# A change to a kernel

A Trainium2 kernel in raw Bass. Each change is traced through the code before it is run; then its result is given, and at the end why.

## The inputs

From the reference program:

~~~python
D_MODEL = 1024
BATCH = 1
SEQ = 256
DEPTH = 1
DEC_BATCH = 8
DEC_SEQ = 8
PAST_LEN = 1024
PAGE_SIZE = 128
GLA_HEADS = 4
GLA_DK = D_MODEL // 2 // GLA_HEADS
GLA_DV = D_MODEL // GLA_HEADS
GLA_LOWRANK = 16
GLA_GATE_NORM = 16.0
GLA_CHUNK = 16
MOBA_HEADS = 8
MOBA_HD = 64
MOBA_BLOCK = 256
MOBA_TOPK = 3
MOBA_QCHUNK = 16
ROPE_THETA = 10000.0
N_EXPERTS = 32
TOP_K = 4
D_FF = D_MODEL
SWIGLU_LIMIT = 7.0
SWIGLU_ALPHA = 1.702
MOE_BLOCK = 128
EPS = 1e-6
GLA_KW = GLA_HEADS * GLA_DK
GLA_VW = GLA_HEADS * GLA_DV
MOBA_W = MOBA_HEADS * MOBA_HD
IN_SPLITS = (GLA_KW, GLA_KW, GLA_VW, GLA_VW, GLA_LOWRANK, MOBA_W, MOBA_W, MOBA_W, D_MODEL, D_MODEL)
IN_WIDTH = 2 * GLA_KW + 2 * GLA_VW + GLA_LOWRANK + 3 * MOBA_W + 2 * D_MODEL
kernel_name = 'hybrid_gla_moba_moe_decode_step'
_drawn_inputs = setup_inputs
def setup_inputs(seed: int = 0) -> dict:
    key = jax.random.key(seed)
    ks = jax.random.split(key, 32)
    n_pages = PAST_LEN // PAGE_SIZE
    n_used = DEC_BATCH * n_pages
    n_pool = n_used + (n_used + 3) // 4
    def nrm(k, shape, scale):
        return jax.random.normal(k, shape, jnp.float32) * scale
    D = D_MODEL
    return {
        'x_prompt': nrm(ks[0], (BATCH, SEQ, D), 1.0),
        'x_sample': nrm(ks[1], (DEC_BATCH, DEC_SEQ, D), 1.0),
        'cache_k': nrm(ks[2], (DEPTH, n_pool, PAGE_SIZE, MOBA_HEADS, MOBA_HD), 1.0),
        'cache_v': nrm(ks[3], (DEPTH, n_pool, PAGE_SIZE, MOBA_HEADS, MOBA_HD), 1.0),
        'state_gla': nrm(ks[4], (DEPTH, DEC_BATCH, GLA_HEADS, GLA_DK, GLA_DV), 1.0),
        'page_table': jax.random.permutation(ks[5], n_pool)[:n_used].reshape(DEC_BATCH, n_pages).astype(jnp.int32),
        'c_prompt': nrm(ks[6], (BATCH, D), 1.0),
        'c_sample': nrm(ks[7], (DEC_BATCH, D), 1.0),
        'w_ada': nrm(ks[8], (DEPTH, D, 6 * D), D ** -0.5),
        'b_ada': nrm(ks[9], (DEPTH, 6 * D), 0.01),
        'g_norm1': 1.0 + nrm(ks[10], (DEPTH, D), 0.02),
        'w_in': nrm(ks[11], (DEPTH, D, IN_WIDTH), D ** -0.5),
        'w_gla_a2': nrm(ks[12], (DEPTH, GLA_LOWRANK, GLA_KW), GLA_LOWRANK ** -0.5),
        'b_gla_a2': nrm(ks[13], (DEPTH, GLA_KW), 0.1),
        'g_gla_head': 1.0 + nrm(ks[14], (DEPTH, GLA_DV), 0.02),
        'w_proj_gla': nrm(ks[15], (DEPTH, GLA_VW, D), GLA_VW ** -0.5),
        'w_proj_moba': nrm(ks[16], (DEPTH, MOBA_W, D), MOBA_W ** -0.5),
        'w_out': nrm(ks[17], (DEPTH, D, D), D ** -0.5),
        'g_norm2': 1.0 + nrm(ks[18], (DEPTH, D), 0.02),
        'w_router': nrm(ks[19], (DEPTH, D, N_EXPERTS), D ** -0.5),
        'b_router': nrm(ks[20], (DEPTH, N_EXPERTS), 0.01),
        'w_gate_up': nrm(ks[21], (DEPTH, N_EXPERTS, D, 2 * D_FF), D ** -0.5),
        'b_gate_up': nrm(ks[22], (DEPTH, N_EXPERTS, 2 * D_FF), 0.01),
        'w_down': nrm(ks[23], (DEPTH, N_EXPERTS, D_FF, D), D_FF ** -0.5),
        'b_down': nrm(ks[24], (DEPTH, N_EXPERTS, D), 0.01),
        'g_final': 1.0 + nrm(ks[25], (D,), 0.02),
    }
def setup_inputs(seed=0):
    import zlib
    import numpy as np
    out = dict(_drawn_inputs(seed))
    spreads = {}
    factors = {'g_norm1': 2.721,
     'g_gla_head': 3.607,
     'b_gate_up': 38.225,
     'b_down': 55.177,
     'g_final': 7.639,
     'g_norm2': 3.526,
     'b_router': 6.247}
    for name, (base, spread) in spreads.items():
        noise = np.random.default_rng([zlib.crc32(name.encode()), seed]).standard_normal(out[name].shape)
        drawn = base * np.exp(spread * noise) if base else spread * noise
        out[name] = __import__('jax').numpy.asarray(drawn.astype(out[name].dtype))
    for name, factor in factors.items():
        out[name] = (out[name] * factor).astype(out[name].dtype)
    return out
~~~

## The kernel

This version passes the check below. Parts that the changes do not touch are left out, as marked.

~~~python
from contextlib import ExitStack
import concourse.bass as bass
from concourse import mybir
F32 = mybir.dt.float32
I32 = mybir.dt.int32
U32 = mybir.dt.uint32
ACT = mybir.ActivationFunctionType
ALU = mybir.AluOpType
AX = mybir.AxisListType.X
P = 128
D = 1024
KD = D // P
NP_TOK, NB, LS = 256, 8, 8
NS_TOK = NB * LS
T = NP_TOK + NS_TOK
# ... lines 16 to 18 left out
MH, HD = 8, 64
PAIRS = MH // 2
PAGE, NPAGES = 128, 8
BLOCK = 256
NBLK = PAGE * NPAGES // BLOCK
# ... lines 24 to 36 left out
SLOT = 4096
RING = 6
PRE = 4
# ... lines 40 to 50 left out
def constants():
# ... lines 52 to 58 left out
    for j, w in enumerate(LEVELS):
# ... lines 60 to 65 left out
    for b in range(NB):
# ... lines 67 to 69 left out
    for t, (t0, n) in enumerate(TILES):
# ... lines 71 to 85 left out
class Steps:
    def __init__(self, engine, sem):
        self.engine, self.sem, self.fixed, self.local, self.loop, self.per = engine, sem, 0, 0, None, 0
    def link(self, ins):
        ins.then_inc(self.sem, 1)
        self.local += 1
        done = self.fixed + self.local
        self.engine.wait_ge(self.sem, done if self.loop is None else self.loop * self.per + done)
    def enter(self, loop, per):
        self.fixed, self.local, self.loop, self.per = self.fixed + self.local, 0, loop, per
    def leave(self, times):
        assert self.local == self.per, (self.local, self.per)
        self.fixed, self.local, self.loop = self.fixed + times * self.per, 0, None
def decoder_layer(nc, x_prompt, x_sample, cache_k, cache_v, state_gla, page_table, c_prompt, c_sample,
                  w_ada, b_ada, g_norm1, w_in, w_gla_a2, b_gla_a2, g_gla_head, w_proj_gla, w_proj_moba,
                  w_out, g_norm2, w_router, b_router, w_gate_up, b_gate_up, w_down, b_down, g_final, consts,
                  y_prompt, y_sample, k_prompt, v_prompt, gla_prompt, k_sample, v_sample, gla_sample):
    with ExitStack() as ctx:
        def sb(name, shape, dt=F32):
            return ctx.enter_context(nc.sbuf_tensor(name, shape, dt))
        def sem(name):
            return ctx.enter_context(nc.semaphore(name))
        h2_rows = nc.dram_tensor("h2_rows", [T, D], F32, kind="Internal").ap()
        ring = sb("ring", [P, RING, SLOT])
        mem = sb("mem", [P, NMEM])
        late = ring[:, PRE:RING, :].rearrange("p a b -> p (a b)")
        def part(base, at, *dims):
            n = 1
            for d in dims:
                n *= d
            v = base[:, at:at + n]
            if len(dims) == 2:
                v = v.rearrange("p (a b) -> p a b", b=dims[1])
            if len(dims) == 3:
                v = v.rearrange("p (a b c) -> p a b c", b=dims[1], c=dims[2])
            return v
        cst = mem[:, 0:NCST]
        def const(name):
            a, n = CST[name]
            return mem[:, a:a + n]
        ident, ones = const("ident"), const("ones")
        o = NCST
        xT = part(mem, o, KD, T)
        hT = part(mem, o + 2560, KD, T)
        grT = part(mem, o + 5120, KD, T)
# ... lines 131 to 137 stand in the diff
        oTg = part(mem, o + 10752, KD, T)
        mqT = part(mem, o + 13312, PAIRS, T)
        mkT = part(mem, o + 14592, PAIRS, T)
        mv_tok = part(mem, o + 15872, 3, MH * HD)
        g0 = o + 17408
        state = part(mem, g0, GH, DV)
        o_tok = part(mem, g0 + 1024, D)
        q32, k32, q64, k64 = (part(mem, g0 + 3072 + 1024 * j, GH, NP_TOK) for j in range(4))
        q128 = part(mem, g0 + 2048, GH, NP_TOK)
        k128 = part(late, 5120, GH, NP_TOK)
        k_tok = part(late, 6144, 2, GH * DK)
        raw = part(mem, g0 + 3072, MH * HD)
        km = part(mem, g0 + 3072, 2, 8, DK)
        qm = part(late, 5120, 2, 8, NS_TOK)
# ... lines 152 to 156 left out
        kTs = part(mem, g0, PAIRS, PAGE * NPAGES)
# ... lines 158 to 160 left out
        qs = part(mem, g0 + 6336, PAIRS, 32)
# ... lines 162 to 247 left out
        ptab = sb("ptab", [P, NB * NPAGES], I32)
        ps = ctx.enter_context(nc.psum_tensor("ps", [P, 8, 512], F32))
        land = [sem(f"land{i}") for i in range(RING)]
        slot_used = sem("slot_used")
        s0_used = sem("s0_used")
        cst_in, vec_in, c_in, x_in_s, wsm_in, pt_in = (sem(n) for n in ("cst_in", "vec_in", "c_in", "x_land", "wsm_in", "pt_in"))
        dve_step, act_step, eps_sb = sem("dve_step"), sem("act_step"), sem("eps_sb")
        vecT_ps, vecT_sb, c_exp, c_silu, cT_ps, cT_sb = (sem(n) for n in ("vecT_ps", "vecT_sb", "c_exp", "c_silu", "cT_ps", "cT_sb"))
        xT_ps, xT_sb, sq_sb, ss_ps = (sem(n) for n in ("xT_ps", "xT_sb", "sq_sb", "ss_ps"))
        ada_ps, mod_rows, modT_ps, mod_done = (sem(n) for n in ("ada_ps", "mod_rows", "modT_ps", "mod_done"))
        hp_sb, h_done, hs_done, rms_sb = sem("hp_sb"), sem("h_done"), sem("hs_done"), sem("rms_sb")
        fm_ps, fm_sb, gr_sb, tm_ps, tm_sb = (sem(n) for n in ("fm_ps", "fm_sb", "gr_sb", "tm_ps", "tm_sb"))
        gla_d, gla_a, q128_sb = sem("gla_d"), sem("gla_a"), sem("q128_sb")
        kt_ps, kt_sb, km_sb, qm_sb, att_ps, att_sb, d_ps, s_new, o_part = (
            sem(n) for n in ("kt_ps", "kt_sb", "km_sb", "qm_sb", "att_ps", "att_sb", "d_ps", "s_new", "o_part"))
        o_sq, o_norm, ot_ps, ot_sb = (sem(n) for n in ("o_sq", "o_norm", "ot_ps", "ot_sb"))
        ms_ps, ms_max, ms_exp, mt_ps, mt_sb, mo_ps, mo_sb, mot_ps, mot_sb = (
            sem(n) for n in ("ms_ps", "ms_max", "ms_exp", "mt_ps", "mt_sb", "mo_ps", "mo_sb", "mot_ps", "mot_sb"))
        q_sb, kt2_ps, kt2_sb, cs_ps, cs_max, cs_exp, cp_ps, cp_a, cp_d, co_ps, co_sb, cot_ps, cot_sb = (
            sem(n) for n in ("q_sb", "kt2_ps", "kt2_sb", "cs_ps", "cs_max", "cs_exp", "cp_ps", "cp_a", "cp_d",
                             "co_ps", "co_sb", "cot_ps", "cot_sb"))
        pj_ps, pj_sb, sq2_sb, ss2_ps, rt_ps, h2t_ps, h2t_sb, h2_out = (
            sem(n) for n in ("pj_ps", "pj_sb", "sq2_sb", "ss2_ps", "rt_ps", "h2t_ps", "h2t_sb", "h2_out"))
        asg_in, lgf_ps, lgf_sb, picked, rank_ps, hot_sb, slots_ps, g_max, g_exp, ix_done, route_done = (
            sem(n) for n in ("asg_in", "lgf_ps", "lgf_sb", "picked", "rank_ps", "hot_sb", "slots_ps", "g_max", "g_exp",
                             "ix_done", "route_done"))
        v_land = [sem("v_land0"), sem("v_land1")]
        x_land = [sem("xg_land0"), sem("xg_land1")]
        b_land = [sem("b_land0"), sem("b_land1")]
        ix_sb, xe_ps, xe_sb, glu_sb, sig_sb, act_sb, at_ps, at_sb, y_sb = (
            sem(n) for n in ("ix_sb", "xe_ps", "xe_sb", "glu_sb", "sig_sb", "act_sb", "at_ps", "at_sb", "y_sb"))
        dve_moe, zero_sb, gfin_in, gate_x_sb, hot2_sb, gsl_ps, gsl_sb = (
            sem(n) for n in ("dve_moe", "zero_sb", "gfin_in", "gate_x_sb", "hot2_sb", "gsl_ps", "gsl_sb"))
# ... lines 281 to 299 stand in the diff
        for n in range(N_PRE):
            pages = N_CACHE <= n < N_PROJ
            if pages and (n - N_CACHE) % 2:
                continue
            total[n % PRE] += 16 * (NPAGES if pages else 1)
            landed[n] = total[n % PRE]
        land0 = total + [0, 0]
        used = {}
        for n, (g, q) in ada_of.items():
            used[n] = (ada_ps, 4 * g + q + 1)
        for j in range(4):
            used[N_BA + j] = (fm_ps, 33 + 4 * j)
        used[N_GQ], used[N_GK] = (fm_ps, 5), (fm_ps, 9)
        for c in range(5):
            used[N_TM[c]] = (tm_ps, 3 * c + 3)
        used[N_GR[0]], used[N_GR[1]] = (fm_ps, 17), (fm_ps, 21)
        for half in range(2):
# ... lines 317 to 323 stand in the diff
        def wait_item(eng, n):
            eng.wait_ge(land[n % PRE], landed[n])
        k_pages = cache_k[0].rearrange("n s h d -> n s (h d)")
        v_pages = cache_v[0].rearrange("n s h d -> n s (h d)")
        block = ctx.enter_context(nc.Block())
        @block.sync
        def _(sp):
            sp.dma_start(cst, consts).then_inc(cst_in, 16)
            sp.dma_start(craw[0:1, :], c_prompt).then_inc(c_in, 16)
            sp.dma_start(craw[1:9, :], c_sample).then_inc(c_in, 16)
            for vec, at, n in ((b_ada, V_BADA, 48), (g_norm1, V_G1, 8), (g_norm2, V_G2, 8), (b_gla_a2, V_BA2, 4), (g_gla_head, V_GH, 2)):
                sp.dma_start(vraw[at:at + n, :], vec[0].rearrange("(a b) -> a b", b=P)).then_inc(vec_in, 16)
            sp.dma_start(x_tok[:, 0:2, :], x_prompt[0].rearrange("(a p) d -> p a d", p=P)).then_inc(x_in_s, 16)
# ... lines 337 to 342 left out
            def load(n):
                if n >= PRE:
                    sp.wait_ge(*used[n - PRE])
                if n in w2d:
                    w, c0 = w2d[n]
                    sp.dma_start(item(n), w[:, c0:c0 + 512].rearrange("(k p) n -> p k n", p=P)).then_inc(land[n % PRE], 16)
                elif n in ada_of:
                    g, q = ada_of[n]
                    sp.dma_start(ring[:, n % PRE, :].rearrange("p (k n) -> p k n", k=2),
                                 w_ada[0, 2 * P * q:2 * P * (q + 1), 2048 * g:2048 * (g + 1)].rearrange("(k p) n -> p k n", p=P)).then_inc(land[n % PRE], 16)
                elif n in (N_S0, N_S0 + 1):
                    b = 4 * (n - N_S0)
                    sp.dma_start(ring[:, n % PRE, :].rearrange("p (b n) -> p b n", n=DV),
                                 state_gla[0, b:b + 4].rearrange("b h k v -> k (b h) v")).then_inc(land[n % PRE], 16)
                else:
                    sp.dma_start(ring[:, n % PRE, :].rearrange("p (k n) -> p k n", n=D),
                                 w_proj_moba[0].rearrange("(k p) n -> p k n", p=P)).then_inc(land[n % PRE], 16)
# ... lines 360 to 364 left out
            load(N_S0 - 1)
            sp.wait_ge(tm_sb, 15)
            sp.dma_start(v_prompt[0, 0].rearrange("(a p) h d -> p a (h d)", p=P), mv_tok[:, 0:2, :]).then_inc(v_out, 16)
            sp.dma_start(v_sample[0].rearrange("b l h d -> (b l) (h d)"), mv_tok[0:64, 2, :]).then_inc(v_out, 16)
            for n in range(N_S0, N_S0 + PRE):
                load(n)
            sp.wait_ge(s_new, 2 * GH)
            sp.dma_start(gla_prompt[0, 0].rearrange("h k v -> k h v"), state).then_inc(gs_out, 16)
            for half in range(2):
                sp.wait_ge(s_new, 2 * GH + 8 * GH)
                n = N_S0 + half
                sp.dma_start(gla_sample[0, 4 * half:4 * half + 4].rearrange("b h k v -> k (b h) v"),
                             ring[:, n % PRE, :].rearrange("p (b n) -> p b n", n=DV)).then_inc(s0_used, 16)
# ... lines 378 to 383 stand in the diff
                for j in range(NPAGES):
                    page = sp.value_load(ptab[0:1, bass.ds(b * NPAGES + j, 1)], min_val=0, max_val=cache_k.shape[1] - 1)
                    sp.dma_start(item(n)[:, j, :], k_pages[bass.ds(page, 1)].rearrange("o s n -> s (o n)")).then_inc(land[n % PRE], 16)
            for b in range(2):
                sp.wait_ge(*used[N_CACHE + 2 * b - PRE])
                key_pages(b, b)
            with sp.Fori(1, NB // 2) as i:
                for par in range(2):
                    b = i * 2 + par
                    sp.wait_ge(kt2_ps, b * 8 - 8)
                    sp.sem_inc(turns, 1)
                    key_pages(b, par)
            for n in range(N_PROJ, N_PRE):
                load(n)
            def expert_slot(e, s):
                if s < PRE:
                    sp.dma_start(ring[:, s, :].rearrange("p (k n) -> p k n", k=2),
                                 w_gate_up[0, bass.ds(e, 1), 2 * P * s:2 * P * (s + 1), :].rearrange("o (k p) n -> p (o k) n", p=P)).then_inc(land[s], 16)
                else:
                    k = s - PRE
                    sp.dma_start(ring[:, s, :].rearrange("p (k n) -> p k n", k=4),
                                 w_down[0, bass.ds(e, 1), 4 * P * k:4 * P * (k + 1), :].rearrange("o (k p) n -> p (o k) n", p=P)).then_inc(land[s], 16)
# ... lines 406 to 414 stand in the diff
                sp.wait_ge(h2t_sb, 2 * t + 2)
                sp.dma_start(h2_rows[t0:t0 + n, :], h2_tok[0:n, t, :]).then_inc(h2_out, 16)
            sp.wait_ge(hs_done, 2)
            sp.wait_ge(h_done, 2 * KD)
            expert_slot(0, PRE)
            expert_slot(0, PRE + 1)
            sp.wait_ge(zero_sb, 2)
            expert_bias(0, 0)
            expert_bias(1, 1)
            def expert_loads(e):
                for s in range(RING):
                    sp.wait_ge(slot_used, e * RING + (s + 1 - RING))
                    expert_slot(e, s)
            expert_loads(1)
            with sp.Fori(1, NE // 2) as i:
# ... lines 430 to 436 left out
            with sp.If(n_extra > 0):
                with sp.Fori(0, NX) as i:
                    with sp.If(i < n_extra):
# ... lines 440 to 442 left out
                        for s in range(RING):
                            expert_slot(e, s)
# ... lines 445 to 457 left out
        def _(pe):
# ... lines 459 to 465 left out
            for k in range(KD):
                if k >= 3:
                    pe.wait_ge(xT_sb, k - 2)
                for t, (t0, n) in enumerate(TILES):
# ... lines 470 to 479 left out
            def ada(g, q):
# ... lines 481 to 485 left out
                w = ring[:, N_ADA[g][q] % PRE, :].rearrange("p (k n) -> p k n", k=2)
# ... lines 487 to 511 left out
            def fm_item(n0, it):
                wait_item(pe, it)
                for m in range(4):
                    fm(n0 + m, item(it)[:, :, m * P:(m + 1) * P])
# ... lines 516 to 524 left out
            for c in range(5):
                wait_item(pe, N_TM[c])
                for t, (t0, n) in enumerate(TILES):
# ... lines 528 to 548 left out
            for j in range(8):
                which, p = divmod(j, 4)
                fm_free(21 + j)
                for t, (t0, n) in enumerate(TILES):
                    last = tr(ps[:, (21 + j) % 3, t0:t0 + n], rot[0:n, which, t, p * P:(p + 1) * P], n)
# ... lines 554 to 559 left out
            for t, (t0, n) in enumerate(TILES):
# ... lines 561 to 563 left out
            def att_scores(u):
# ... lines 565 to 568 left out
                for j, (kk, qq) in enumerate(((ekT, eqT), (elT, e0T), (k32, q32), (k64, q64))):
# ... lines 570 to 586 left out
            def o_transposes(t):
                n = TILES[t][1]
                pe.wait_ge(o_norm, GH * (t + 1))
                if t:
                    pe.wait_ge(ot_sb, t)
# ... lines 592 to 602 left out
            for h in range(GH):
# ... lines 604 to 617 left out
                def delta(c):
                    pe.wait_ge(s_new, max(2 * GH, x0 + c - 2))
                    if h == 0 and c == 2:
                        pe.wait_ge(ot_sb, 2)
# ... lines 622 to 624 left out
                for c in range(8):
                    prior = ring[:, (N_S0 + c // 4) % PRE, ((c % 4) * GH + h) * DV:((c % 4) * GH + h + 1) * DV]
# ... lines 627 to 631 left out
            pe.wait_ge(ot_sb, 3)
            def gate_job(n):
                it, m = N_BA + (n - 29) // 4, (n - 29) % 4
                wait_item(pe, it)
                if n >= 31:
                    pe.wait_ge(fm_sb, n - 1)
                for k in range(KD):
                    last = mm(ps[:, n % 2, 0:T], item(it)[:, k, m * P:(m + 1) * P], hT[:, k, :], start=k == 0, stop=k == KD - 1)
                last.then_inc(fm_ps, 1)
            def prompt_scores(h):
# ... lines 642 to 644 left out
                bank = 2 + h % 2
                mm(ps[:, bank, 0:128], mqT[q0:q0 + HD, p, 0:128], mkT[q0:q0 + HD, p, 0:128], start=True, stop=True)
                mm(ps[:, bank, 128:384], mqT[q0:q0 + HD, p, 128:256], mkT[q0:q0 + HD, p, 0:256], start=True, stop=True).then_inc(ms_ps, 1)
# ... lines 648 to 654 left out
            def prompt_values(h):
# ... lines 656 to 658 left out
                bank, hs = 6 + h % 2, slice(h * HD, (h + 1) * HD)
                mm(ps[:, bank, 0:HD], ptp[:, h % 2, 0:P], mv_tok[:, 0, hs], start=True, stop=True)
                mm(ps[:, bank, HD:2 * HD], ptp[:, h % 2, P:2 * P], mv_tok[:, 0, hs], start=True, stop=False)
                mm(ps[:, bank, HD:2 * HD], ptp[:, h % 2, 2 * P:3 * P], mv_tok[:, 1, hs], start=False, stop=True).then_inc(mo_ps, 1)
# ... lines 663 to 670 left out
            pe.wait_ge(mo_sb, MH)
            for p in range(PAIRS):
                for t in range(2):
                    last = tr(ps[:, 4 + p // 2, (p % 2) * 256 + t * P:(p % 2) * 256 + (t + 1) * P], om_tok[:, t, p * P:(p + 1) * P])
            last.then_inc(mot_ps, 1)
            pe.wait_ge(mot_sb, 2)
            pe.wait_ge(fm_sb, 45)
            def probs_copied(n):
                pe.wait_ge(cp_a, n)
                pe.wait_ge(cp_d, n)
            def cache_keys(b, half, par):
                nk = N_CACHE + 2 * par
                pe.wait_ge(land[nk % PRE], half * (16 * NPAGES) + landed[nk])
                for jj in range(2 * PAIRS):
# ... lines 685 to 690 stand in the diff
            def cache_scores(b):
                pe.wait_ge(kt2_sb, b * 8 + 8)
                pe.wait_ge(q_sb, b + 1)
                for f in range(2):
                    for p in range(PAIRS):
                        mm(ps[32 * p:32 * p + 32, 4 + f, :], qs[:, p, :], kTs[:, p, 512 * f:512 * f + 512], start=True, stop=True)
                for p in range(PAIRS):
                    last = mm(ps[32 * p:32 * p + 32, 6, 0:NS_TOK], qs[:, p, :], mkT[:, p, NP_TOK:T], start=True, stop=True)
                last.then_inc(cs_ps, 1)
            def cache_probs(b, keys_before):
                pe.wait_ge(kt2_sb, keys_before)
                pe.wait_ge(cs_exp, b + 1)
                for j in range(NPAGES):
                    last = tr(ps[:, j // 4, (j % 4) * P:(j % 4 + 1) * P], pex[:, j * P:(j + 1) * P])
                last = tr(ps[0:NS_TOK, 2, 0:P], pex[:, PAGE * NPAGES:])
                last.then_inc(cp_ps, 1)
            def cache_values(b, half, par):
                nv = N_CACHE + 2 * par + 1
                pe.wait_ge(v_land[par], (half + 1) * (16 * NPAGES))
                for j in range(NPAGES + 1):
                    for p in range(PAIRS):
                        if j < NPAGES:
                            last = mm(ps[32 * p:32 * p + 32, 7, 0:P], pts[:, j, 32 * p:32 * p + 32], item(nv)[:, j, p * P:(p + 1) * P],
                                      start=j == 0, stop=False)
                        else:
                            last = mm(ps[32 * p:32 * p + 32, 7, 0:P], pto[:, 32 * p:32 * p + 32],
                                      mv_tok[:, 2, p * P:(p + 1) * P], start=False, stop=True)
                last.then_inc(co_ps, 1)
            def cache_out(b):
                pe.wait_ge(co_sb, b + 1)
                tr(ps[:, 7, 0:P], osm).then_inc(cot_ps, 1)
            def square_sum(k):
                pe.wait_ge(sq2_sb, k + 1)
                last = mm(ps[:, 4, 0:T], ones, sq[:, k, :], start=k == 0, stop=k == KD - 1)
                if k == KD - 1:
# ... lines 726 to 743 stand in the diff
            cache_scores(0)
            cache_keys(1, 0, 1)
# ... lines 746 to 774 stand in the diff
            square_sum(6)
            square_sum(7)
            pe.wait_ge(hs_done, 2)
            for a in range(2):
                for j in range(4):
                    pe.wait_ge(h_done, KD + 4 * a + j + 1)
                    last = mm(ps[32 * j:32 * j + 32, 5, 0:T], w_rt[:, 4 * a + j, :], hT[:, 4 * a + j, :], start=a == 0, stop=a == 1)
            last.then_inc(lgf_ps, 1)
            pe.wait_ge(lgf_sb, 1)
            for t, (t0, n) in enumerate(TILES):
                last = mm(ps[0:n, 6, NE * t:NE * t + NE], lg_f[:, t0:t0 + n], const("stack"), start=True, stop=True)
            last.then_inc(rt_ps, 1)
            for t, (t0, n) in enumerate(TILES):
# ... lines 788 to 820 left out
            def xe_transposes(par, gathered):
                pe.wait_ge(x_land[par], gathered)
                pe.sem_inc(turns, 1)
# ... lines 824 to 831 left out
            def gate_up(par, n, weights):
                pe.wait_ge(xe_sb, n + 1)
                for s in range(PRE):
                    pe.wait_ge(land[s], weights + land0[s])
                    w = ring[:, s, :].rearrange("p (k n) -> p k n", k=2)
# ... lines 837 to 841 left out
            def down(par, n, weights, copied):
# ... lines 843 to 850 left out
                for s in range(2):
                    pe.wait_ge(land[PRE + s], weights)
                    w = ring[:, PRE + s, :].rearrange("p (k n) -> p k n", k=4)
# ... lines 854 to 857 left out
            def combine(par, t, bank, done):
                t0, n = TILES[t]
                for f in range(2):
                    rows = slice(64 * f, 64 * f + 64)
                    last = mm(ps[0:n, bank + f, :], spread[par][rows, t0:t0 + n], y_out[par][rows, :], start=True, stop=True)
                last.then_inc(done, 1)
            def expert(par, n, turn):
# ... lines 865 to 872 left out
                pe.sem_inc(turns, 1)
# ... lines 874 to 900 left out
            with pe.Fori(0, NE // 2 - 2) as i:
# ... lines 902 to 915 left out
            with pe.If(n_extra > 0):
                with pe.Fori(0, NX) as i:
                    with pe.If(i < n_extra):
# ... lines 919 to 930 left out
                        pe.sem_inc(turns, 1)
# ... lines 932 to 940 left out
        def _(act):
# ... lines 942 to 956 left out
            for n in range(13):
                act.wait_ge(fm_ps, n + 1)
                bank = ps[:, n % 3, 0:T]
                if n == 0:
                    a.copy(gaT[0:16, :], bank[0:16, :]).then_inc(fm_sb, 1)
                elif n < 5:
                    a.copy(gqT[:, n - 1, :], bank).then_inc(fm_sb, 1)
                elif n < 9:
                    a.copy(gkT[:, n - 5, :], bank).then_inc(fm_sb, 1)
                else:
                    h = n - 9
                    a.activation(elT[:, h, :], bank, ACT.Identity, bias=vT[:, V_BA2 + h:V_BA2 + h + 1]).then_inc(fm_sb, 1)
# ... lines 969 to 982 left out
            for n in range(21, 29):
                act.wait_ge(fm_ps, n + 1)
                which, p = divmod(n - 21, 4)
                a.copy((mqT, mkT)[which][:, p, :], ps[:, n % 3, 0:T]).then_inc(fm_sb, 1)
# ... lines 987 to 989 left out
            for t, (t0, n) in enumerate(TILES):
# ... lines 991 to 1002 left out
            for h in range(MH):
# ... lines 1004 to 1010 left out
                for t, (c0, c1) in enumerate(((0, P), (P, 3 * P))):
                    last = a.activation(e[:, c0:c1], x[:, c0:c1], ACT.Exp, scale=HD ** -0.5, bias=colB[:, 2 * (h % 2) + t:2 * (h % 2) + t + 1],
# ... lines 1013 to 1020 left out
            for f in range(2):
                a.copy(oTm[:, 2 * f:2 * f + 2, 0:NP_TOK], ps[:, 4 + f, :].rearrange("p (a b) -> p a b", b=NP_TOK)).then_inc(mot_sb, 1)
            def cache_keys(b):
                for jj in range(8):
                    act.wait_ge(kt2_ps, b * 8 + jj + 1)
                    f = jj % 2
                    a.copy(kTs[:, jj // 2, 512 * f:512 * f + 512], ps[:, jj % 4, :]).then_inc(kt2_sb, 1)
            def cache_exp(b):
                act.wait_ge(cs_max, b + 1)
                for j in range(NBLK + 1):
                    c0, c1 = (BLOCK * j, BLOCK * (j + 1)) if j < NBLK else (PAGE * NPAGES, PAGE * NPAGES + NS_TOK)
                    src = ps[:, 4 + j // 2, (j % 2) * BLOCK:(j % 2 + 1) * BLOCK] if j < NBLK else tmp[:, 0:NS_TOK]
                    last = a.activation(pex[:, c0:c1], src, ACT.Exp, scale=HD ** -0.5, bias=colB[:, j:j + 1], accum_out=colC[:, j:j + 1])
# ... lines 1034 to 1038 left out
            with act.Fori(0, NB - 1) as b:
                cache_keys(b + 1)
                cache_exp(b)
            cache_exp(NB - 1)
# ... lines 1043 to 1053 left out
            for t, (t0, n) in enumerate(TILES):
# ... lines 1055 to 1078 left out
            with act.Fori(0, NE // 2 - 1) as i:
# ... lines 1080 to 1091 left out
            with act.If(n_extra > 0):
                with act.Fori(0, NX) as i:
# ... lines 1094 to 1099 left out
            for t in range(3):
                n = TILES[t][1]
                act.wait_ge(x3_sb[t], 1)
                a.activation(ring[0:n, 3 + t, 0:D], x_res[0:n, t, :], ACT.Square, accum_out=ssq[0:n, t:t + 1]).then_inc(rms3_sb[t], 1)
# ... lines 1104 to 1106 left out
        def _(dve):
            v = nc.vector
            st = Steps(dve, dve_step)
            link = st.link
# ... lines 1111 to 1127 left out
            def modulation(g):
# ... lines 1129 to 1132 left out
                for j in range(4):
                    src = ps[:, 7, :].rearrange("p (c r) -> p c r", c=4)[:, :, 32 * j:32 * j + 9]
                    add = vT[:, V_BADA + 16 * g + 4 * j:V_BADA + 16 * g + 4 * j + 4, None].to_broadcast([P, 4, 9])
                    last = v.tensor_tensor(modT[:, 2 * g + j // 2, 4 * (j % 2):4 * (j % 2) + 4, :], src, add, ALU.add)
# ... lines 1137 to 1139 left out
            def modulated(shift):
                hs = hT[:, :, NP_TOK:T].rearrange("p k (b l) -> p k b l", l=LS)
                link(v.tensor_tensor(hT[:, :, NP_TOK:T], xT[:, :, NP_TOK:T], rstd[:, None, NP_TOK:T].to_broadcast([P, KD, NS_TOK]), ALU.mult))
                link(v.tensor_tensor(hs, hs, s1[:, :, 1:9, None].to_broadcast([P, KD, NB, LS]), ALU.mult))
                v.tensor_tensor(hs, hs, modT[:, shift, :, 1:9, None].to_broadcast([P, KD, NB, LS]), ALU.add).then_inc(hs_done, 1)
# ... lines 1145 to 1150 left out
            def chunks(x, which):
                if which == 0:
# ... lines 1153 to 1160 left out
            def level(w, q, k, e, q2, k2):
                for src, dst, mine, other in ((q, q2, 1, 0), (k, k2, 0, 1)):
                    if dst is None:
                        continue
                    for h in range(GH):
                        x, y = (z[:, h, 0:NP_TOK].rearrange("p (c a l) -> p a c l", a=2, l=w) for z in (src, dst))
# ... lines 1167 to 1212 left out
            for n in range(15):
# ... lines 1214 to 1216 left out
                bank = ps[0:rows, 3 + t, :]
                if t == 2:
# ... lines 1219 to 1221 left out
                    if c in (2, 3):
                        link(last)
                        bank = raw[0:rows, :]
                    else:
                        last.then_inc(tm_sb, 1)
                elif c < 2:
                    v.tensor_copy(v_tok[0:rows, t, 512 * c:512 * c + 512], bank).then_inc(tm_sb, 1)
                elif c == 4:
                    v.tensor_copy(mv_tok[0:rows, t, :], bank).then_inc(tm_sb, 1)
                if 2 <= c < 4:
                    x = bank.rearrange("p (h a d) -> p h a d", a=2, d=HD // 2)
# ... lines 1233 to 1279 left out
            def gated(t):
                t0, n = TILES[t]
                dve.wait_ge(ot_ps, t + 1)
                for f in range(2):
                    for j in range(2):
                        src = ps[:, 2 if f else 7, 0:4 * n].rearrange("p (h j n) -> p j h n", j=2, n=n)[:, j]
                        gr = grT[:, 4 * f:4 * f + 4, t0:t0 + n].rearrange("p (h j) n -> p j h n", j=2)[:, j]
                        to = oTg[:, 4 * f:4 * f + 4, t0:t0 + n].rearrange("p (h j) n -> p j h n", j=2)[:, j]
                        last = v.scalar_tensor_tensor(to, src, vT[:, V_GH + j:V_GH + j + 1], gr, ALU.mult, ALU.mult)
                last.then_inc(ot_sb, 1)
# ... lines 1290 to 1312 left out
            for h in range(GH):
# ... lines 1314 to 1321 left out
                for c in range(8):
# ... lines 1323 to 1328 left out
                    s0 = ring[:, (N_S0 + c // 4) % PRE, ((c % 4) * GH + h) * DV:((c % 4) * GH + h + 1) * DV]
# ... lines 1330 to 1355 left out
            def queries(b):
                for hh in range(2):
                    rows = slice(64 * hh, 64 * hh + 64)
                    last = v.tensor_copy(qs[rows, :, 8 * hh:8 * hh + 8], mqT[rows, :, bass.ds(b * LS + NP_TOK, LS)])
                last.then_inc(q_sb, 1)
            def cache_max(b):
                dve.wait_ge(cs_ps, b + 1)
                sc = ps[:, 4:6, :].rearrange("p a (b c) -> p a b c", c=BLOCK)
                gsum4 = colA[:, 0:4]
                v.tensor_reduce(gsum4.rearrange("p (a b) -> p a b", b=2), sc, AX, ALU.add)
                v.tensor_reduce(colD[:, 0:4].rearrange("p (a b) -> p a b", b=2), sc, AX, ALU.max)
                link(v.tensor_tensor(tmp[:, 0:NS_TOK], ps[:, 6, 0:NS_TOK], const("own")[:, bass.ds(b * NS_TOK, NS_TOK)], ALU.add))
                v.tensor_reduce(colD[:, 4:5], tmp[:, 0:NS_TOK], AX, ALU.max)
                mine = gsum4[:, :, None].to_broadcast([P, 4, 4])
                other = gsum4[:, None, :].to_broadcast([P, 4, 4])
                w = tmp[:, 64:80].rearrange("p (a b) -> p a b", b=4)
                w2 = tmp[:, 80:96].rearrange("p (a b) -> p a b", b=4)
                tri = const("tri").rearrange("p (a b) -> p a b", b=4)
                v.tensor_tensor(w, other, mine, ALU.is_gt)
                link(v.tensor_tensor(w2, other, mine, ALU.is_equal))
                link(v.tensor_tensor(w2, w2, tri, ALU.mult))
                link(v.tensor_tensor(w, w, w2, ALU.add))
                link(v.tensor_reduce(colA[:, 4:8], w, AX, ALU.add))
                link(v.tensor_scalar(colA[:, 8:12], colA[:, 4:8], 3.0, NEG, ALU.is_ge, ALU.mult))
                link(v.tensor_tensor(colD[:, 0:4], colD[:, 0:4], colA[:, 8:12], ALU.add))
                link(v.tensor_reduce(colD[:, 5:6], colD[:, 0:5], AX, ALU.max))
                link(v.tensor_scalar(colB[:, 4:5], colD[:, 5:6], -HD ** -0.5, None, ALU.mult))
                v.tensor_scalar(colB[:, 0:4], colA[:, 8:12], colB[:, 4:5], None, ALU.add).then_inc(cs_max, 1)
            def cache_probs(b):
                dve.wait_ge(cs_exp, b + 1)
                link(v.tensor_reduce(colD[:, 8:9], colC[:, 0:5], AX, ALU.add))
                link(v.reciprocal(colD[:, 9:10], colD[:, 8:9]))
                dve.wait_ge(cp_ps, b + 1)
                v.tensor_copy(pts[:, 4:8, :], ps[:, 1, :].rearrange("p (a b) -> p a b", b=P)).then_inc(cp_d, 1)
            def cache_scale(b):
                dve.wait_ge(co_ps, b + 1)
                v.tensor_scalar(osm, ps[:, 7, 0:P], colD[:, 9:10], None, ALU.mult).then_inc(co_sb, 1)
            def cache_out(b):
                dve.wait_ge(cot_ps, b + 1)
                for hh in range(2):
                    rows = slice(64 * hh, 64 * hh + 64)
                    src = ps[rows, 7, 0:P].rearrange("p (a r) -> p a r", r=32)[:, :, 8 * hh:8 * hh + 8]
                    last = v.tensor_copy(oTm[rows, :, bass.ds(b * LS + NP_TOK, LS)], src)
                last.then_inc(cot_sb, 1)
# ... lines 1400 to 1406 stand in the diff
                    link(v.tensor_tensor(bbT[:, m, :], bank, bbT[:, m, :], ALU.mult))
                    v.tensor_tensor(hT[:, m, :], baT[:, m, :], bbT[:, m, :], ALU.add).then_inc(pj_sb, 1)
                else:
                    v.scalar_tensor_tensor(xT[:, m, 0:NP_TOK], bank[:, 0:NP_TOK], modT[:, 2, m, 0:1], xT[:, m, 0:NP_TOK], ALU.mult, ALU.add)
                    w = tmp[:, 0:NS_TOK].rearrange("p (b l) -> p b l", l=LS)
                    link(v.tensor_tensor(w, bank[:, NP_TOK:T].rearrange("p (b l) -> p b l", l=LS),
                                         modT[:, 2, m, 1:9, None].to_broadcast([P, NB, LS]), ALU.mult))
                    v.tensor_tensor(xT[:, m, NP_TOK:T], xT[:, m, NP_TOK:T], tmp[:, 0:NS_TOK], ALU.add).then_inc(pj_sb, 1)
                    dve.wait_ge(pj_sb, n + 1)
                    v.tensor_tensor(sq[:, m, :], xT[:, m, :], xT[:, m, :], ALU.mult).then_inc(sq2_sb, 1)
            queries(0)
# ... lines 1418 to 1440 stand in the diff
            modulated(3)
            dve.wait_ge(asg_in, 1)
            v.tensor_copy(asgf, asg[:])
            v.tensor_copy(gate_x.rearrange("p k (b l) -> p k b l", l=LS), modT[:, 5, :, 1:9, None].to_broadcast([P, KD, NB, LS])).then_inc(gate_x_sb, 1)
            link(v.memset(lg, 0.0))
            dve.wait_ge(rt_ps, 1)
            for t, (t0, n) in enumerate(TILES):
                last = v.tensor_tensor(lg[0:n, t, :], ps[0:n, 6, NE * t:NE * t + NE], b_rt[0:n, :], ALU.add)
            link(last)
            for t in range(3):
                last = v.max(top[:, t, :], lg[:, t, :])
            link(last)
            for t in range(3):
# ... lines 1454 to 1467 left out
            for t, (t0, n) in enumerate(TILES):
# ... lines 1469 to 1507 left out
            for t, (t0, n) in enumerate(TILES):
                last = v.reciprocal(gsum[0:n, t:t + 1], gsum[0:n, t:t + 1])
            link(last)
            for t, (t0, n) in enumerate(TILES):
# ... lines 1512 to 1518 left out
            def activated(n):
                dve.wait_ge(slot_used, n * RING + PRE)
# ... lines 1521 to 1532 left out
            def summed(t, bank):
                n = TILES[t][1]
                g = (gate_s if t == 2 else gate_p)[0:n, :]
                return (v.tensor_tensor(y_gated[0:n, :].rearrange("p (f d) -> p f d", f=2), ps[0:n, bank:bank + 2, :],
                                        g.rearrange("p (f d) -> p f d", f=2), ALU.mult),
                        lambda: v.tensor_tensor(x_res[0:n, t, :], x_res[0:n, t, :], y_gated[0:n, :], ALU.add))
            def add_rows(t, bank, tiles):
                dve.wait_ge(comb_ps, tiles + 1)
                dve.wait_ge(sum_sb, tiles)
                first, second = summed(t, bank)
# ... lines 1543 to 1561 left out
            with dve.Fori(0, NE // 2 - 1) as i:
# ... lines 1563 to 1573 left out
            with dve.If(n_extra > 0):
                with dve.Fori(0, NX) as i:
                    with dve.If(i < n_extra):
# ... lines 1577 to 1584 left out
                        dve.sem_inc(turns, 1)
# ... lines 1586 to 1602 left out
        def _(pool):
# ... lines 1604 to 1611 left out
            for b in range(2):
                pool.wait_ge(*used[N_CACHE + 2 * b + 1 - PRE])
                value_pages(b, b)
            with pool.Fori(1, NB // 2) as i:
                for par in range(2):
                    b = i * 2 + par
                    pool.wait_ge(co_ps, b - 1)
                    pool.sem_inc(turns, 1)
                    value_pages(b, par)
            pool.wait_ge(pj_sb, 24)
# ... lines 1622 to 1628 left out
            def gather(par, col, turn):
                g.tensor_copy(tok_col[0:BT, par:par + 1], tok_ix[0:BT, bass.ds(col, 1)]).then_inc(ix_sb, 1)
                pool.wait_ge(ix_sb, turn)
                pool.sem_inc(turns, 1)
# ... lines 1633 to 1637 left out
            with pool.Fori(0, NE // 2) as i:
# ... lines 1639 to 1646 left out
            with pool.If(n_extra > 0):
                with pool.Fori(0, NX) as i:
# ... lines 1649 to 1653 left out
_INS = ['x_prompt', 'x_sample', 'cache_k', 'cache_v', 'state_gla', 'page_table', 'c_prompt', 'c_sample',
        'w_ada', 'b_ada', 'g_norm1', 'w_in', 'w_gla_a2', 'b_gla_a2', 'g_gla_head', 'w_proj_gla', 'w_proj_moba',
        'w_out', 'g_norm2', 'w_router', 'b_router', 'w_gate_up', 'b_gate_up', 'w_down', 'b_down', 'g_final']
_OUTS = [(1, 256, 1024), (8, 8, 1024), (1, 1, 256, 8, 64), (1, 1, 256, 8, 64), (1, 1, 4, 128, 256),
         (1, 8, 8, 8, 64), (1, 8, 8, 8, 64), (1, 8, 4, 128, 256)]
def kernel(**inputs):
# ... lines 1660 to 1666 left out
    args += [nc.dram_tensor(f"out_{i}", shape, F32, kind="ExternalOutput").ap() for i, shape in enumerate(_OUTS)]
# ... lines 1668 to 1670 left out
~~~

## The check

Each version is built for the chip and then run in the instruction-level simulator with its race detector on. The run must end, and the outputs must be finite and agree with the reference within bounds. A version can fail by a data race, a semaphore race, a deadlock, NaN or inf, wrong values, a read of memory that it has not written, or a refusal by the build. The simulator fills memory that was never written with NaN and refuses most reads of bytes that still belong to an earlier tile.

## Change 1, to the kernel above

~~~diff
--- before.py
+++ after.py
@@ -131,7 +131,8 @@
         sq = grT
         v_tok = part(mem, o + 7680, 3, D)
         x_tok = v_tok
-        oTm = part(mem, o + 7680, PAIRS, T)
+        aux = part(mem, o + 5120, KD, 512)
+        oTm = part(mem, o + 9472, PAIRS, T)
         h2_tok = v_tok
         gqT = part(mem, o + 10752, GH, T)
         gkT = part(mem, o + 12032, GH, T)
@@ -281,19 +282,19 @@
         spread_sb, comb_ps, gated_sb, sum_sb, last_ps, last_sb = (
             sem(n) for n in ("spread_sb", "comb_ps", "gated_sb", "sum_sb", "last_ps", "last_sb"))
         x3_sb, rms3_sb, rinv_sb, out_sb = ([sem(f"{w}{t}") for t in range(3)] for w in ("x3_sb", "rms3_sb", "rinv_sb", "out_sb"))
-        turns = sem("turns")
+        turns, aux_in = sem("turns"), sem("aux_in")
         k_out, v_out, gs_out, y_stored = (sem(n) for n in ("k_out", "v_out", "gs_out", "y_stored"))
         N_ADA = [[0, 1, 2, 3], [7, 9, 11, 13], [15, 17, 19, 20]]
         N_GQ, N_GK, N_TM, N_GR = 4, 5, (6, 8, 10, 12, 14), (16, 18)
         N_S0, N_BA, N_CACHE, N_PROJ = 21, 23, 27, 43
-        N_PRE = 48
+        N_PRE = 47
         w_in2 = w_in[0]
         w2d = {N_GQ: (w_in2, C_GQ), N_GK: (w_in2, C_GK)}
         for c, c0 in enumerate((C_GV, C_GV + 512, C_MQ, C_MK, C_MV)):
             w2d[N_TM[c]] = (w_in2, c0)
         for c in range(2):
             w2d[N_GR[c]], w2d[N_BA + c], w2d[N_BA + 2 + c] = (w_in2, C_GR + 512 * c), (w_in2, C_BA + 512 * c), (w_in2, C_BB + 512 * c)
-        for n, w, c0 in ((N_PROJ, w_proj_gla, 0), (N_PROJ + 1, w_proj_gla, 512), (N_PROJ + 3, w_out, 0), (N_PROJ + 4, w_out, 512)):
+        for n, w, c0 in ((N_PROJ, w_proj_gla, 512), (N_PROJ + 2, w_out, 0), (N_PROJ + 3, w_out, 512)):
             w2d[n] = (w[0], c0)
         ada_of = {N_ADA[g][q]: (g, q) for g in range(3) for q in range(4)}
         landed, total = {}, [0] * PRE
@@ -317,7 +318,7 @@
             used[N_S0 + half] = (s0_used, 16 * (half + 1))
         for b in range(NB):
             used[N_CACHE + 2 * b], used[N_CACHE + 2 * b + 1] = (kt2_ps, 8 * b + 8), (co_ps, b + 1)
-        for j, jobs in enumerate((4, 8, 16, 20, 24)):
+        for j, jobs in enumerate((8, 16, 20, 24)):
             used[N_PROJ + j] = (pj_ps, jobs)
         def item(n):
             return ring[:, n % PRE, :].rearrange("p (a b) -> p a b", b=512)
@@ -378,6 +379,8 @@
                 sp.wait_ge(s0_used, 16 * (half + 1))
             for n in range(N_S0 + PRE, N_CACHE):
                 load(n)
+            sp.wait_ge(ot_sb, 3)
+            sp.dma_start(aux, w_proj_gla[0][:, 0:512].rearrange("(k p) n -> p k n", p=P)).then_inc(aux_in, 16)
             sp.wait_ge(pt_in, 16)
             def key_pages(b, par):
                 n = N_CACHE + 2 * par
@@ -406,9 +409,9 @@
             def expert_bias(e, par):
                 sp.dma_start(bias[par][0:1, 0:2 * D], b_gate_up[0, bass.ds(e, 1), :]).then_inc(b_land[par], 16)
                 sp.dma_start(bias[par][0:1, 2 * D:3 * D], b_down[0, bass.ds(e, 1), :]).then_inc(b_land[par], 16)
-            for s in range(PRE):
-                sp.wait_ge(*used[N_PRE - PRE + s])
-                expert_slot(0, s)
+            for n in range(N_PRE - PRE, N_PRE):
+                sp.wait_ge(*used[n])
+                expert_slot(0, n % PRE)
             sp.wait_ge(cot_sb, NB + 1)
             sp.dma_start(gfin, g_final.rearrange("(o d) -> o d", o=1).to_broadcast([P, D])).then_inc(gfin_in, 16)
             for t, (t0, n) in enumerate(TILES):
@@ -685,6 +688,8 @@
                     p, f = divmod(jj, 2)
                     if jj >= 4:
                         pe.wait_ge(kt2_sb, b * 8 + jj - 3)
+                    if jj == 3 and 2 <= b <= 5:
+                        pe.wait_ge(pj_sb, b - 1)
                     for q in range(4):
                         last = tr(ps[:, jj % 4, q * P:(q + 1) * P], item(nk)[:, 4 * f + q, p * P:(p + 1) * P])
                     last.then_inc(kt2_ps, 1)
@@ -726,18 +731,22 @@
                     last.then_inc(ss2_ps, 1)
             def project(n):
                 which, m = divmod(n, KD)
-                it = N_PROJ + (m // 4 if which == 0 else 2 if which == 1 else 3 + m // 4)
-                wait_item(pe, it)
+                it = N_PROJ + (0 if which == 0 else 1 if which == 1 else 2 + m // 4)
+                if n < 4:
+                    pe.wait_ge(aux_in, 16)
+                else:
+                    wait_item(pe, it)
                 if n >= 4:
                     pe.wait_ge(pj_sb, n - 3)
                 if n == 16:
                     pe.wait_ge(pj_sb, 16)
                 kc = PAIRS if which == 1 else KD
-                w = ring[:, it % PRE, :].rearrange("p (k n) -> p k n", k=kc)
+                w = aux if n < 4 else ring[:, it % PRE, :].rearrange("p (k n) -> p k n", k=kc)
                 src = (oTg, oTm, hT)[which]
+                bank = ps[:, 3, 0:T] if n < 4 else ps[:, n % 4, 0:T]
                 c0 = m * P if which == 1 else (m % 4) * P
                 for k in range(kc):
-                    last = mm(ps[:, n % 4, 0:T], w[:, k, c0:c0 + P], src[:, k, :], start=k == 0, stop=k == kc - 1)
+                    last = mm(bank, w[:, k, c0:c0 + P], src[:, k, :], start=k == 0, stop=k == kc - 1)
                 last.then_inc(pj_ps, 1)
             pe.sem_inc(cot_sb, 1)
             cache_keys(0, 0, 0)
@@ -746,29 +755,32 @@
             cache_probs(0, 15)
             def cache_turn(b, half, par):
                 cache_scores(b)
+                if b <= 4:
+                    project(b - 1)
                 probs_copied(b)
                 cache_keys(b + 1, half + par, 1 - par)
                 pe.wait_ge(cot_sb, b)
                 cache_values(b - 1, half + par - 1, 1 - par)
                 cache_probs(b, b * 8 + 15)
                 cache_out(b - 1)
-            with pe.Fori(0, NB // 2 - 1) as i:
-                for sub in range(2):
-                    cache_turn(i * 2 + 1 + sub, i + sub, 1 - sub)
+            for b in range(1, NB - 1):
+                cache_turn(b, b // 2, b % 2)
             cache_scores(NB - 1)
             probs_copied(NB - 1)
-            for n in range(4):
+            for n in range(4, 7):
                 project(n)
             pe.wait_ge(cot_sb, NB - 1)
             cache_values(NB - 2, NB // 2 - 1, 0)
-            pe.wait_ge(pj_sb, 4)
+            pe.wait_ge(pj_sb, 7)
             cache_probs(NB - 1, NB * 8)
             cache_out(NB - 2)
             probs_copied(NB)
             pe.wait_ge(cot_sb, NB)
             cache_values(NB - 1, NB // 2 - 1, 1)
             cache_out(NB - 1)
-            for n in range(4, 24):
+            project(7)
+            pe.wait_ge(cot_sb, NB + 1)
+            for n in range(8, 24):
                 project(n)
                 if n > 17:
                     square_sum(n - 18)
@@ -1400,7 +1412,7 @@
             def projected(n):
                 which, m = divmod(n, KD)
                 dve.wait_ge(pj_ps, n + 1)
-                bank = ps[:, n % 4, 0:T]
+                bank = ps[:, 3, 0:T] if n < 4 else ps[:, n % 4, 0:T]
                 if which == 0:
                     v.tensor_tensor(baT[:, m, :], bank, baT[:, m, :], ALU.mult).then_inc(pj_sb, 1)
                 elif which == 1:
@@ -1418,23 +1430,23 @@
             cache_max(0)
             queries(1)
             cache_probs(0)
-            with dve.Fori(0, NB - 2) as i:
-                st.enter(i, 11)
-                cache_max(i + 1)
-                queries(i + 2)
-                cache_scale(i)
-                cache_probs(i + 1)
-                cache_out(i)
-            st.leave(NB - 2)
+            for b in range(1, NB - 1):
+                cache_max(b)
+                if b <= 4:
+                    projected(b - 1)
+                queries(b + 1)
+                cache_scale(b - 1)
+                cache_probs(b)
+                cache_out(b - 1)
             cache_max(NB - 1)
-            for n in range(4):
+            for n in range(4, 7):
                 projected(n)
             cache_scale(NB - 2)
             cache_probs(NB - 1)
             cache_out(NB - 2)
             cache_scale(NB - 1)
             cache_out(NB - 1)
-            for n in range(4, 24):
+            for n in range(7, 24):
                 projected(n)
             scale_gain(V_G2, 4)
             inverse_rms(rms_sb, 2)
~~~

### Trace

1. The hunks, in order.
- Layout: `aux` is added at `o + 5120`, shape [128, 8, 512]; `oTm` moves from `o + 7680` to `o + 9472`.
- Semaphores and items: `aux_in` is added; `N_PRE` goes from 48 to 47; `w2d` drops the first half of `w_proj_gla`.
- `used` for projection items: pj_ps 8, 16, 20, 24.
- SP: after `ot_sb` 3 it loads `aux`. Expert 0's slots are loaded in the order of items 43..46.
- PE: `cache_keys` gains a `pj_sb` wait at jj 3; `project` uses `aux` and bank 3 for n < 4; the cache loop is unrolled; projections 0..3 move into turns 1..4; a `cot_sb` wait is added before n = 8.
- DVE: `projected` takes the same bank; the loop is unrolled; `st.enter` and `st.leave` go.

2. Layout. With T = 320, `grT` covers o+5120..7680 and `v_tok` o+7680..10752. `aux` is 4096 words, o+5120..9216. `oTm` is 1280 words, o+9472..10752, ending where `gqT` and `oTg` begin. `aux` and `oTm` are therefore disjoint, and no new space is taken. `aux` overlays `grT`/`sq` and the front of `v_tok`; `oTm` overlays the tail of `v_tok`.

3. Can the `aux` DMA overwrite live data? SP waits for `ot_sb` 3. `gated(t)` reads `grT` and then does `last.then_inc(ot_sb, 1)`, so the third increment follows its last read. PE reads of `v_tok` precede the third output transpose, and SP has also passed `s_new` at 2·4+8·4 = 40, which follows the state deltas. The `x_tok` use is far earlier. The later user is `sq` in `projected(16)`, which waits for `pj_ps` 17, after projects 0..3 have read `aux`. `h2_tok` follows those too. Other aliases could be declared in lines 162 to 247, which are left out; nothing printed places one here.

4. `oTm` at its new address. ACT writes the prompt part after `mot_ps`, and PE issues that after `pe.wait_ge(ot_sb, 3)`, so `v_tok` is dead. DVE writes the sample part later still. `h2_tok` is written after the projections that read `oTm`. This closes.

5. Does SP's new wait form a cycle? `gated(2)` needs PE transposes and DVE work; its state items were loaded earlier on SP. The gate items 25 and 26 are already issued before the new wait. Nothing before `ot_sb` 3 needs key pages. No cycle.

6. Ring items. 43, 44, 45, 46 fall in slots 3, 0, 1, 2. `load(43)` waits `used[39]` = kt2_ps 56 (keys of b = 6, slot 3); 44 waits co_ps 7 (values b = 6, slot 0); 45 waits kt2_ps 64 (slot 1); 46 waits co_ps 8 (slot 2). In `load`, 43, 45 and 46 are in `w2d`; 44 takes the final branch, `w_proj_moba`. `total` runs over 47 items, so `land0[3]` no longer counts item 47, matching the loads issued.

7. Expert 0's reloads: slot 3 after pj_ps 8 (projects 4..7 read it), slot 0 after 16, slot 1 after 20, slot 2 after 24. `project` picks items 43; 44; 45 + m//4, in agreement. PE's `wait_item` for each item precedes the `pj_ps` count that allows the next increment of that `land`, so the waits are not ambiguous.

8. Weight indexing. n = 0..3 reads `aux[:, k, m*128:...]`, columns 0..511. n = 4..7 reads item 43 (columns 512..1023) at `(m % 4) * P` = 0..384. The `aux` DMA is shaped like the other weight loads, and PE waits `aux_in` 16, the full count of its only DMA. First read follows the write.

9. Bank 3 in turn 1. `cache_scores(1)` waits kt2_sb 16, so ACT has copied jj 7 of keys 1 from bank 3. `project(0)` writes bank 3. `cache_keys(2)` fills banks 0..2, then at jj 3 waits pj_sb 1, given by `projected(0)` after its read. Turn 4: `project(3)`, then keys 5 wait pj_sb 4. Turns 5 and 6 project nothing, and keys 6 and 7 need no wait. `cache_probs` uses only banks 0..2. DVE's bank 3 read therefore meets neither PE writing nor ACT reading that bank, which the Trainium skill's PSUM page would make a collision.

10. Does that jj 3 wait hang? DVE reaches `projected(b-1)` after `cache_max(b)`, which needs cs_ps b+1 from `cache_scores(b)`, issued before `project(b-1)`. DVE's preceding `cache_out(b-2)` needs only PE's previous turn. In turn 1, `cache_probs(0)` needs cp_ps 1, also earlier on PE. ACT's key copies for b+1 come after its exp for b-1, whose maximum is already available. Progress holds.

11. The unrolled arguments. The old b = 2i+1+sub with (half, par) = (i+sub, 1-sub) gives (1,0,1), (2,1,0), ..., (6,3,0). The new b//2 and b%2 give the same for 1..6. b is a Python integer, so `2 <= b <= 5` is decided at build time.

12. `Steps`. `cache_max` has 9 links and `cache_probs` 2, the 11 of `st.enter(i, 11)`. Unrolled, `local` counts the same 66. `projected(0..7)` has no link.

13. Tail. `probs_copied(7)` frees banks 0..2; projects 4, 5, 6 use banks 0, 1, 2, and DVE reads them after `cache_max(7)`, raising pj_sb to 7. `pe.wait_ge(pj_sb, 7)` precedes `cache_probs(7)`. Project 7 uses bank 3 with pj_sb 4. Project 8 uses bank 0 with pj_sb 5 and after `probs_copied(8)`.

14. Can project 8 read `oTm` before the last sample columns? pj_sb 5 now comes before `cache_out(7)`, so the former order is lost. The new `pe.wait_ge(cot_sb, NB + 1)` asks for 9: PE's initial 1 plus eight `cache_out` increments. DVE gives the last without needing project 8. SP already waits for the same 9. Closed.

15. Early `projected` operands. `baT` is multiplied from turn 1. PE passed `fm_sb` 45 before the cache phase, so `pj_ps` carries the gate results' order, subject to unseen ACT lines. One operand is PSUM and one SBUF, which VectorE allows. Matmul output is 320 fp32, inside a bank.

16. Forecast: no fault is found. The riskiest new access is the shared use of bank 3, closed by `pe.wait_ge(pj_sb, b - 1)` and by the kt2_sb wait in `cache_scores`; the `oTm` read is closed by the `cot_sb` wait. The remaining doubt is an alias in the omitted buffer declarations.

Verdict before the run: it passes the check (chance of passing: 84 in 100).

### Result

The version passed the check. It also gave the right result on a Trainium2 chip.

## Why change 1 passed

A near version failed with a data race:

~~~text
RaceCondition: Single-core race (core 0)
READ(mem) without proper synchronization with prior op WRITE(mem) which is DVE instruction #531, but this READ is only synchronized with DVE instructions through #530.
Prior Instruction I-5457 : DVE TensorCopy wait:S[cot_ps]>=8 out=[dt.float32@mem_set+12337:[[28248, 64], [320, 4], [1, 8]]] in=[dt.float32@ps_set+3584:[[4096, 64], [32, 4], [1, 8]]] 
Current Instruction I-2995 :  PE Matmult wait:S[pj_sb]>=5 out=[dt.float32@ps_set:[[4096, 128], [1, 320]]] in=[dt.float32@mem_set+12025:[[28248, 128], [1, 320]], dt.float32@ring_set:[[24576, 128], [1, 128]]] start_tensor_calc=True stop_tensor_calc=False tile_size=(128, 128) tile_position=(0, 0) 
~~~

From that version to this one:

~~~diff
--- before.py
+++ after.py
@@ -768,9 +768,9 @@
             cache_scores(NB - 1)
             probs_copied(NB - 1)
-            for n in range(4, 8):
+            for n in range(4, 7):
                 project(n)
             pe.wait_ge(cot_sb, NB - 1)
             cache_values(NB - 2, NB // 2 - 1, 0)
-            pe.wait_ge(pj_sb, 8)
+            pe.wait_ge(pj_sb, 7)
             cache_probs(NB - 1, NB * 8)
             cache_out(NB - 2)
@@ -779,4 +779,6 @@
             cache_values(NB - 1, NB // 2 - 1, 1)
             cache_out(NB - 1)
+            project(7)
+            pe.wait_ge(cot_sb, NB + 1)
             for n in range(8, 24):
                 project(n)
@@ -1438,5 +1440,5 @@
                 cache_out(b - 1)
             cache_max(NB - 1)
-            for n in range(4, 8):
+            for n in range(4, 7):
                 projected(n)
             cache_scale(NB - 2)
@@ -1445,5 +1447,5 @@
             cache_scale(NB - 1)
             cache_out(NB - 1)
-            for n in range(8, 24):
+            for n in range(7, 24):
                 projected(n)
             scale_gain(V_G2, 4)
~~~

The easiest place to break is `project(8)`, the first projection whose `src` is `oTm`. `cache_out(NB - 1)` on DVE writes that tile's last sample columns, and PE's other wait on DVE there, `pe.wait_ge(pj_sb, n - 3)`, asks only for 5. The fifth `pj_sb` increment comes from `projected(4)`, which this change moved ahead of `cache_out(7)` in DVE order.

The line that keeps it right is `pe.wait_ge(cot_sb, NB + 1)`. PE's own `pe.sem_inc(cot_sb, 1)` plus eight `cache_out` increments make 9, so the wait needs the last one.

The near version lacked that line and ran `for n in range(4, 8):` before the last cache steps. Its message pairs a DVE TensorCopy waiting `cot_ps`>=8, the first half of `cache_out(7)`, with a PE Matmult waiting `pj_sb`>=5. The write starts at 12337, the read at 12025; the difference 312 is `b * LS + NP_TOK` = 56 + 256 inside `oTm`. DVE #531 was not covered; the read was ordered only through #530.

Before the change `projected(4)` followed `cache_out(NB - 1)` on DVE, so the same `pj_sb` 5 sufficed. The rule, that a read of another engine's write needs a wait on an increment no earlier than the write, comes from the code and the message.

The trace in hindsight. The forecast was right. Step 14 decided it: it asks whether project 8 can read `oTm` too early, notes that `pj_sb` 5 now precedes `cache_out(7)`, and closes it with the count 9; the near version's message is that very pair. Step 13's banks and counts recompute, as do step 12's 9 + 2 links over 6 turns, 66. Step 3 (order of `v_tok` reads) and step 15 (ACT's gate lines) rested partly on left-out lines, and step 16 left an alias in unseen declarations open; the clean simulator run found no such conflict, and the chip run gave the right result.

To carry over. When consumer work on one engine is moved ahead of another producer on that same engine, recheck each counter wait that ordered that producer only because its increment came later, here `pj_sb` 5 for `oTm`.
